# Activation used for the retention gate in the paired "r"/"b" chunk epilogue (done_rb)

A Trainium2 kernel in Tile, reviewed for correctness before it was run.

## The reference

~~~python
import jax
import jax.numpy as jnp
from jax import lax
import numpy as np
D_MODEL = 2048
BATCH = 1
SEQ = 256
DEPTH = 1
RET_HEADS = 4
RET_DV = D_MODEL // RET_HEADS
RET_DK = RET_DV // 2
RET_CHUNK = 256
RET_THETA = 10000.0
ATT_HEAD_DIM = 64
ATT_HEADS = D_MODEL // ATT_HEAD_DIM
ATT_KV_HEADS = ATT_HEADS // 8
WINDOW = 128
ATT_BLOCK = WINDOW
ROPE_THETA = 500000.0
ROPE_DIM = ATT_HEAD_DIM // 4
D_FF = ((-(-8 * D_MODEL // 3) + 255) // 256) * 256
DEEPNORM_ALPHA = (2.0 * DEPTH) ** 0.25
DEEPNORM_BETA = (8.0 * DEPTH) ** -0.25
LN_EPS = 1e-5
GN_EPS = 1e-5
kernel_name = 'hybrid_retention_swa_sink_deepnorm'
def _in_proj_sizes():
    return (RET_HEADS * RET_DK, RET_HEADS * RET_DK, RET_HEADS * RET_DV, RET_HEADS * RET_DV,
            ATT_HEADS * ATT_HEAD_DIM, ATT_KV_HEADS * ATT_HEAD_DIM, ATT_KV_HEADS * ATT_HEAD_DIM,
            D_MODEL, D_MODEL)
def _in_proj_scales():
    b = DEEPNORM_BETA
    return (1.0, 1.0, b, 1.0, 1.0, 1.0, b, 1.0, 1.0)
def layer_norm(x, g, b):
    xf = x.astype(jnp.float32)
    mu = jnp.mean(xf, axis=-1, keepdims=True)
    var = jnp.mean(jnp.square(xf - mu), axis=-1, keepdims=True)
    return ((xf - mu) * lax.rsqrt(var + LN_EPS)).astype(x.dtype) * g + b
def rotary_tables(positions, inv_freq, dtype):
    ang = positions.astype(jnp.float32)[..., None] * inv_freq
    return (jnp.cos(ang)[:, :, None, :].astype(dtype),
            jnp.sin(ang)[:, :, None, :].astype(dtype))
def apply_rotary(x, cos, sin):
    x1, x2 = jnp.split(x, 2, axis=-1)
    return jnp.concatenate([x1 * cos - x2 * sin, x2 * cos + x1 * sin], axis=-1)
def retention_branch(q, k, v, g, gn_g, gn_b, positions):
    bsz, seq, nh, dk = q.shape
    dv = v.shape[-1]
    inv_freq = 1.0 / (RET_THETA ** jnp.linspace(0.0, 1.0, dk // 2, dtype=jnp.float32))
    cos, sin = rotary_tables(positions, inv_freq, q.dtype)
    q = apply_rotary(q, cos, sin) * (dk ** -0.5)
    k = apply_rotary(k, cos, sin)
    log_gamma = jnp.log(1.0 - jnp.exp2(-5.0 - jnp.arange(nh, dtype=jnp.float32)))
    c = RET_CHUNK
    n = seq // c
    qc = q.reshape(bsz, n, c, nh, dk)
    kc = k.reshape(bsz, n, c, nh, dk)
    vc = v.reshape(bsz, n, c, nh, dv)
    idx = jnp.arange(c, dtype=jnp.float32)
    diff = idx[:, None] - idx[None, :]
    intra_decay = jnp.where(diff >= 0.0,
                            jnp.exp(log_gamma[:, None, None] * jnp.maximum(diff, 0.0)), 0.0)
    s = jnp.einsum('bnchd,bnmhd->bnhcm', qc, kc) * intra_decay.astype(q.dtype)
    inner = jnp.einsum('bnhcm,bnmhe->bnche', s, vc)
    k_decay = jnp.exp(log_gamma[:, None] * (c - 1.0 - idx)[None, :])
    q_decay = jnp.exp(log_gamma[:, None] * (idx + 1.0)[None, :])
    chunk_decay = jnp.exp(log_gamma * c)[None, :, None, None]
    kv = jnp.einsum('bnmhd,hm,bnmhe->nbhde', kc.astype(jnp.float32), k_decay,
                    vc.astype(jnp.float32))
    def step(state, kv_chunk):
        return state * chunk_decay + kv_chunk, state
    _, prev = lax.scan(step, jnp.zeros(kv.shape[1:], jnp.float32), kv)
    cross = jnp.einsum('bnchd,hc,nbhde->bnche', qc.astype(jnp.float32), q_decay, prev)
    y = (inner.astype(jnp.float32) + cross).reshape(bsz, seq, nh, dv)
    mu = jnp.mean(y, axis=-1, keepdims=True)
    var = jnp.mean(jnp.square(y - mu), axis=-1, keepdims=True)
    y = ((y - mu) * lax.rsqrt(var + GN_EPS)).reshape(bsz, seq, nh * dv).astype(v.dtype)
    y = y * gn_g + gn_b
    return jax.nn.silu(g) * y
def sliding_window_sink_attention(q, k, v, sinks, positions):
    bsz, seq, hq, d = q.shape
    hkv = k.shape[2]
    grp = hq // hkv
    inv_freq = 1.0 / (ROPE_THETA ** (jnp.arange(0, ROPE_DIM, 2, dtype=jnp.float32) / ROPE_DIM))
    cos, sin = rotary_tables(positions, inv_freq, q.dtype)
    q = jnp.concatenate([apply_rotary(q[..., :ROPE_DIM], cos, sin), q[..., ROPE_DIM:]], axis=-1)
    k = jnp.concatenate([apply_rotary(k[..., :ROPE_DIM], cos, sin), k[..., ROPE_DIM:]], axis=-1)
    bq = ATT_BLOCK
    n = seq // bq
    qb = q.reshape(bsz, n, bq, hkv, grp, d)
    kb = k.reshape(bsz, n, bq, hkv, d)
    vb = v.reshape(bsz, n, bq, hkv, d)
    kpad = jnp.zeros_like(kb[:, :1])
    vpad = jnp.zeros_like(vb[:, :1])
    kw = jnp.concatenate([jnp.concatenate([kpad, kb[:, :-1]], axis=1), kb], axis=2)
    vw = jnp.concatenate([jnp.concatenate([vpad, vb[:, :-1]], axis=1), vb], axis=2)
    s = jnp.einsum('bnqhgd,bnkhd->bnhgqk', qb, kw).astype(jnp.float32) * (d ** -0.5)
    qi = jnp.arange(bq)[:, None]
    kj = jnp.arange(2 * bq)[None, :]
    dist = qi + bq - kj
    band = (dist >= 0) & (dist < WINDOW)
    valid = (jnp.arange(n)[:, None, None] > 0) | (kj[None] >= bq)
    mask = band[None] & valid
    s = jnp.where(mask[None, :, None, None], s, -jnp.inf)
    sink = sinks.astype(jnp.float32).reshape(hkv, grp)[:, :, None, None]
    m = jnp.maximum(jnp.max(s, axis=-1, keepdims=True), sink)
    p = jnp.exp(s - m)
    p = p / (jnp.sum(p, axis=-1, keepdims=True) + jnp.exp(sink - m))
    o = jnp.einsum('bnhgqk,bnkhd->bnqhgd', p.astype(v.dtype), vw)
    return o.reshape(bsz, seq, hq * d)
def setup_inputs(seed: int = 0) -> dict:
    key = jax.random.key(seed)
    ks = jax.random.split(key, 16)
    f32 = jnp.float32
    x = jax.random.normal(ks[0], (BATCH, SEQ, D_MODEL), f32)
    start = jax.random.randint(ks[1], (BATCH, 1), 0, 1024, dtype=jnp.int32)
    positions = start + jnp.arange(SEQ, dtype=jnp.int32)[None, :]
    sizes = _in_proj_sizes()
    scales = _in_proj_scales()
    seg_keys = jax.random.split(ks[2], len(sizes))
    w_in = jnp.concatenate(
        [jax.random.normal(sk, (DEPTH, D_MODEL, sz), f32) * (D_MODEL ** -0.5 * sc)
         for sk, sz, sc in zip(seg_keys, sizes, scales)], axis=-1)
    ret_gn_g = 1.0 + 0.02 * jax.random.normal(ks[3], (DEPTH, RET_HEADS * RET_DV), f32)
    ret_gn_b = 0.02 * jax.random.normal(ks[4], (DEPTH, RET_HEADS * RET_DV), f32)
    att_sinks = 0.5 * jax.random.normal(ks[5], (DEPTH, ATT_HEADS), f32)
    w_out = jax.random.normal(ks[6], (DEPTH, D_MODEL, D_MODEL), f32) * (D_MODEL ** -0.5 * DEEPNORM_BETA)
    ln1_g = 1.0 + 0.02 * jax.random.normal(ks[7], (DEPTH, D_MODEL), f32)
    ln1_b = 0.02 * jax.random.normal(ks[8], (DEPTH, D_MODEL), f32)
    w_gate = jax.random.normal(ks[9], (DEPTH, D_MODEL, D_FF), f32) * (D_MODEL ** -0.5 * DEEPNORM_BETA)
    w_up = jax.random.normal(ks[10], (DEPTH, D_MODEL, D_FF), f32) * (D_MODEL ** -0.5 * DEEPNORM_BETA)
    w_down = jax.random.normal(ks[11], (DEPTH, D_FF, D_MODEL), f32) * (D_FF ** -0.5 * DEEPNORM_BETA)
    ln2_g = 1.0 + 0.02 * jax.random.normal(ks[12], (DEPTH, D_MODEL), f32)
    ln2_b = 0.02 * jax.random.normal(ks[13], (DEPTH, D_MODEL), f32)
    return {'x': x, 'positions': positions, 'w_in': w_in, 'ret_gn_g': ret_gn_g,
            'ret_gn_b': ret_gn_b, 'att_sinks': att_sinks, 'w_out': w_out,
            'ln1_g': ln1_g, 'ln1_b': ln1_b, 'w_gate': w_gate, 'w_up': w_up,
            'w_down': w_down, 'ln2_g': ln2_g, 'ln2_b': ln2_b}
def reference(x, positions, w_in, ret_gn_g, ret_gn_b, att_sinks, w_out, ln1_g, ln1_b,
              w_gate, w_up, w_down, ln2_g, ln2_b):
    bsz, seq, _ = x.shape
    splits = np.cumsum(_in_proj_sizes())[:-1].tolist()
    h = x
    for l in range(DEPTH):
        proj = h @ w_in[l]
        rq, rk, rv, rg, aq, ak, av, gate_a, gate_b = jnp.split(proj, splits, axis=-1)
        ret = retention_branch(rq.reshape(bsz, seq, RET_HEADS, RET_DK),
                               rk.reshape(bsz, seq, RET_HEADS, RET_DK),
                               rv.reshape(bsz, seq, RET_HEADS, RET_DV),
                               rg, ret_gn_g[l], ret_gn_b[l], positions)
        att = sliding_window_sink_attention(aq.reshape(bsz, seq, ATT_HEADS, ATT_HEAD_DIM),
                                            ak.reshape(bsz, seq, ATT_KV_HEADS, ATT_HEAD_DIM),
                                            av.reshape(bsz, seq, ATT_KV_HEADS, ATT_HEAD_DIM),
                                            att_sinks[l], positions)
        merged = jax.nn.sigmoid(gate_a) * ret + jax.nn.sigmoid(gate_b) * att
        h = layer_norm(DEEPNORM_ALPHA * h + merged @ w_out[l], ln1_g[l], ln1_b[l])
        ffn = (jax.nn.silu(h @ w_gate[l]) * (h @ w_up[l])) @ w_down[l]
        h = layer_norm(DEEPNORM_ALPHA * h + ffn, ln2_g[l], ln2_b[l])
    return h
_drawn_inputs = setup_inputs
def setup_inputs(seed=0):
    import zlib
    import numpy as np
    out = dict(_drawn_inputs(seed))
    spreads = {}
    factors = {'ret_gn_g': 28.672,
     'ret_gn_b': 27.774,
     'att_sinks': 60.668,
     'ln1_g': 7.593,
     'ln1_b': 7.7,
     'ln2_g': 8.407,
     'ln2_b': 8.045}
    for name, (base, spread) in spreads.items():
        noise = np.random.default_rng([zlib.crc32(name.encode()), seed]).standard_normal(out[name].shape)
        drawn = base * np.exp(spread * noise) if base else spread * noise
        out[name] = jnp.asarray(drawn.astype(out[name].dtype))
    for name, factor in factors.items():
        out[name] = (out[name] * factor).astype(out[name].dtype)
    return out
~~~

## The kernel before

This version passed the check below.

Parts that the change does not touch are left out, as marked.

~~~python
import math
from contextlib import ExitStack
import numpy as np
import concourse.bass as bass
import concourse.tile as tile
from concourse import mybir
F32 = mybir.dt.float32
F32R = mybir.dt.float32r
I32 = mybir.dt.int32
AF = mybir.ActivationFunctionType
ALU = mybir.AluOpType
RIGHT = "right"
P = 128
SEQ = 256
DM = 2048
DFF = 5632
C = 512
KT = DM // P
KB = 4
KS = 4
HD = 64
NSPL = 3
NSPL0 = 3
NWARM = 3
TD = 14
CP = 1
NQ = 3
NX = 2
PG = 4
NGEN = 3
PC = 2
NH = 32
NKV = 4
RH = 4
ALPHA = 2.0 ** 0.25
EPS = 1e-5
NEG = -3.0e38
TWO_PI = 2.0 * math.pi
PI_LO = 3.1415925
FREQ_HEX = (
# ... lines 41 to 53 left out
NFR = 136
LINE = 64
NFL = 160
XT = 2
# ... lines 58 to 84 left out
def layer_kernel(ctx, tc, a, out):
    nc = tc.nc
    PS = bass.MemoryType.PSUM
    const = ctx.enter_context(tc.tile_pool(name="const", bufs=1))
    edge = ctx.enter_context(tc.tile_pool(name="edge", bufs=1, side=RIGHT))
    edge.tile([P, 24], F32, name="edge")
    rawp = ctx.enter_context(tc.tile_pool(name="raw", bufs=3))
    spl = ctx.enter_context(tc.tile_pool(name="spl", bufs=NSPL))
    psc = ctx.enter_context(ExitStack())
    psp = {}
    def banks(*kinds):
        psc.close()
        psp.clear()
        for nm, nb in kinds:
            psp[nm] = psc.enter_context(tc.tile_pool(name=nm, bufs=nb, space=PS, reuse_waits="tile"))
    SPLIT = (("acc", 4), ("tr", 2), ("mx", 2))
    banks(*SPLIT)
    def bank(kind, shape):
        if "all" in psp:
            return psp["all"].tile(shape, F32, name="bank")
        return psp[kind].tile(shape, F32, name=kind)
    small = ctx.enter_context(tc.tile_pool(name="small", bufs=4))
# ... lines 107 to 130 left out
    class Chunk:
        def __init__(self, src, nk, lhs, done, sizes=None, order=None, wide=False):
# ... lines 133 to 144 left out
            ns = len(self.steps)
            self.order = order(ns) if order else [(i, (0, 1)) for i in range(ns)]
            self.raw = {}
            self.hl = {}
# ... lines 149 to 155 left out
        def slot(self, i):
            if self.extra(i):
                return "spx", XT
            return ("spl", NSPL) if self.src is not None else ("spl0", NSPL0)
        def dma(self, b):
            k, n = self.blocks[b]
# ... lines 162 to 165 left out
            r = rawp.tile([P, KB, C], F32, name="raw")
            if n == KB:
                nc.sync.dma_start(out=r, in_=self.src[k // KB])
            else:
                o = k % KB
                nc.sync.dma_start(out=r[:, 0:n], in_=self.src[k // KB][:, o:o + n])
            self.raw[b] = r
        def cast(self, i):
            k, m, b, o = self.steps[i]
            r = self.raw[b][:, o:o + m]
            if self.src is None:
                h = ini.tile([P, max(XS), C], F32R, name="wh1", bufs=NSPL0)
                l = ini.tile([P, max(XS), C], F32R, name="wl1", bufs=NSPL0)
            elif self.extra(i):
                h = sc["spx"].tile([P, KS, C], F32R, name="wh2")
                l = sc["spx"].tile([P, KS, C], F32R, name="wl2")
            else:
                h = spl.tile([P, KS, C], F32R, name="wh")
                l = spl.tile([P, KS, C], F32R, name="wl")
# ... lines 185 to 211 left out
    class PairChunk:
        FORM = {"R": (("P1", "A11", 0), ("C11", "A12", 1), ("C12", "S4", 2)),
                "T": (("P5", "S1", 0), ("P7", "S3", 1), ("P6", "S2", 2), ("C21", "A22", 3))}
        def __init__(self, src, seq, lhs, lhs_s, mid, done, quiet=False):
# ... lines 216 to 218 left out
            self.need = {}
            for b, (kind, kp) in enumerate(seq):
                for u in ("RT" if kind == "S" else "s"):
                    self.steps.append((u, kp, b))
                    for p, _ in self.parts(u, kp):
# ... lines 224 to 239 left out
        def slot(self, i):
            return ("sp2", 1) if self.steps[i][0] == "T" else ("spl", NSPL)
        def dma(self, b):
            r = rawp.tile([P, KB, C], F32, name="raw")
            nc.sync.dma_start(out=r, in_=self.src[self.blocks[b][1]])
            self.raw[b] = r
        def cast(self, i):
            u, kp, b = self.steps[i]
            r = self.raw[b]
            if u == "R":
                x = sc["tp"].tile([P, 4, C], F32, name="tsum")
# ... lines 251 to 254 left out
            if u == "T":
                h = sc["sp2"].tile([P, KS, C], F32R, name="th")
                l = sc["sp2"].tile([P, KS, C], F32R, name="tl")
                r, h_, l_ = self.tsum, h, l
            else:
                h = spl.tile([P, KS, C], F32R, name="wh")
                l = spl.tile([P, KS, C], F32R, name="wl")
# ... lines 262 to 267 left out
        def mm(self, i, ts):
            u, kp, b = self.steps[i]
            wh, wl = self.hl.pop(i)
            for p, arg in self.parts(u, kp):
# ... lines 272 to 274 left out
                elif arg[1][0] == "A":
                    xh, xl = self.lhs(2 * kp + int(arg[1][2]) - 1, int(arg[1][1]) - 1)
                else:
                    xh, xl = self.lhs_s(kp, int(arg[1][1]) - 1)
                if p not in self.acc:
# ... lines 280 to 293 left out
    LOOK_B = 3
    XB = 6
    class Stream:
# ... lines 297 to 308 left out
        def ahead(self):
            while True:
                cb = self.casts[min(self.ci, len(self.casts) - 1)][2]
                while self.bi < min(len(self.blocks), cb + (LOOK_B if cb >= len(XS) - LOOK_B else XB - 1)):
                    ch, b = self.blocks[self.bi]
                    ch.dma(b)
# ... lines 315 to 342 left out
    cst = const.tile([P, LINE * -(-NC0 // LINE)], F32, name="cst")
    ident = cst[:, 0:P]
    freq = cst[:, P:NC0]
    halfpi = const.tile([P, LINE], F32, name="halfpi")[:, 0:1]
# ... lines 347 to 352 left out
    def rsqrt(dst, var):
        t = small.tile([P, 1], F32, name="rs")
        nc.vector.tensor_scalar(out=t, in0=var, scalar1=EPS, scalar2=None, op0=ALU.add)
        nc.vector.reciprocal(out=t, in_=t)
        nc.scalar.activation(out=dst, in_=t, func=AF.Sqrt)
    inp = ExitStack()
    xp = inp.enter_context(tc.tile_pool(name="xp", bufs=1))
    xh = xp.tile([P, KT, SEQ], F32R, name="xh")
    xl = xp.tile([P, KT, SEQ], F32R, name="xl")
    att = xp.tile([P, 2, DM], F32, name="att")
    st_all = xp.tile([P, RH, 384], F32, name="st_all")
    xsc = ExitStack()
    xa = xsc.enter_context(tc.tile_pool(name="xa", bufs=1))
    msk = xa.tile([P, RH * 384 + 256], F32, name="msk")
    dmask = msk[:, 0:RH * 384].rearrange("p (h c) -> p h c", h=RH)
    bmask = msk[:, RH * 384:]
    sinks = xa.tile([P, LINE], F32, name="sinks")[:, 0:NH]
    cosr = xa.tile([P, 2, NFL], F32, name="cosr")[:, :, 0:NFR]
    sinr = xa.tile([P, 2, NFL], F32, name="sinr")[:, :, 0:NFR]
    sinn = xa.tile([P, 2, NFL], F32, name="sinn")[:, :, 0:NFR]
    kT = xa.tile([P, NKV, SEQ], F32, name="kT")
    kvt = xa.tile([P, 2, C], F32, name="kvt")
    isc = ExitStack()
    ini = isc.enter_context(tc.tile_pool(name="ini", bufs=1))
    warm = ini.tile([P, P + C], F32, name="warm")
# ... lines 378 to 382 left out
    XS = [1, 1, 1, 1, 2, 2, 2, 2, 2, 2]
    xraw = {}
    def x_dma(b):
        k = sum(XS[:b])
        r = ini.tile([P, max(XS), SEQ + C], F32, name="xraw", bufs=XB)
        nc.sync.dma_start(out=r[:, 0:XS[b]], in_=a["xw"][:, k:k + XS[b]])
        xraw[b] = r
        if b == 2:
            nc.scalar.dma_start(out=cst[:, 0:NC0], in_=a["consts"][:, 0:NC0])
            xraw["pos"] = xa.tile([P, LINE], I32, name="posi")[:, 0:2]
# ... lines 393 to 401 left out
    def tables():
# ... lines 403 to 411 left out
        posf = xa.tile([P, LINE], F32, name="posf")[:, 0:2]
# ... lines 413 to 432 left out
        for i, cc in enumerate((c20, c8, c4)):
# ... lines 434 to 437 left out
            if hi is None:
                hi = t
            else:
                nc.vector.tensor_add(out=hi, in0=hi, in1=t)
            yield
# ... lines 443 to 454 left out
        nc.vector.scalar_tensor_tensor(out=tmp, in0=hi, scalar=-1.0, in1=hi, op0=ALU.mult, op1=ALU.max)
        nc.scalar.activation(out=sinr, in_=hi, func=AF.Sin)
        nc.scalar.activation(out=sinn, in_=hi, func=AF.Sin, scale=-1.0)
        nc.scalar.activation(out=cosr, in_=tmp, func=AF.Sin, scale=-1.0, bias=halfpi)
        yield
    def rot_small(x16, t, n):
        sh = [P, n, 2, 8]
        t1 = ap_.tile([P, n, 2, 8], F32, name="ra")
        t2 = ap_.tile([P, n, 2, 8], F32, name="rb")
# ... lines 464 to 481 left out
    def akv_bg():
        for t in range(2):
            rot_small(kvt[:, t, 0:256].rearrange("p (h d) -> p h d", d=HD)[:, :, 0:16].rearrange("p h (a b) -> p h a b", a=2), t, NKV)
            kd = ap_.tile([P, NKV, 2, HD], F32, name="kd")
            kv_ = kvt[:, t, 0:256].rearrange("p (h d) -> p h d", d=HD)
            for u in range(2):
                nc.vector.tensor_copy(out=kd[:, :, u], in_=kv_)
            yield
            ps = transpose4([kd[:, g].rearrange("p a d -> p (a d)") for g in range(NKV)])
            yield
            nc.scalar.copy(out=kT[:, :, t * P:(t + 1) * P], in_=ps)
            yield
    def done_aq(ch, t, g):
        q = ap_.tile([P, C], F32, name="q", bufs=4)
        nc.scalar.copy(out=q, in_=ch.acc[t])
        Job(attention(g, t, q), [jobs["akv"]])
    def attention(g, t, q):
        for _ in range(3 * t):
            yield
        rot_small(q.rearrange("p (h d) -> p h d", d=HD)[:, :, 0:16].rearrange("p h (a b) -> p h a b", a=2), t, 8)
        yield
        ps = transpose4([q[:, i * P:(i + 1) * P] for i in range(4)])
        yield
        qT = ap_.tile([P, 4, P], F32, name="qT")
        nc.scalar.copy(out=qT, in_=ps)
        yield
        nk = t + 1
        W = nk * P
        per = C // W
        sm = ap_.tile([P, 8, W], F32, name="sm")
        mx = small.tile([P, 8], F32, name="mx8")
        sums = small.tile([P, 8], F32, name="sums")
        mk = bmask[:, P:2 * P] if t == 0 else bmask
        for j in range(4 // per):
            sps = [bank("mx", [P, per, W]) for _ in range(2)]
            hs = [(j * 2 * per + 2 * i + u, u, i) for i in range(per) for u in range(2)]
            for h, u, i in hs:
                nc.tensor.matmul(sps[u][:, i], lhsT=qT[u * HD:(u + 1) * HD, h // 2], rhs=kT[u * HD:(u + 1) * HD, g, 0:W], start=True, stop=True)
            yield
            for h, u, i in hs:
                nc.vector.tensor_tensor_reduce(out=sm[:, h], in0=sps[u][:, i], in1=mk, scale=HD ** -0.5,
                                               scalar=sinks[:, g * 8 + h:g * 8 + h + 1],
                                               op0=ALU.add, op1=ALU.max, accum_out=mx[:, h:h + 1])
        es = small.tile([P, 8], F32, name="es")
        nc.vector.tensor_sub(out=es, in0=sinks[:, g * 8:g * 8 + 8], in1=mx)
        nm = small.tile([P, 8], F32, name="nm")
        nc.vector.tensor_scalar(out=nm, in0=mx, scalar1=-1.0, scalar2=None, op0=ALU.mult)
        nc.scalar.activation(out=es, in_=es, func=AF.Exp)
        for h in range(8):
            nc.scalar.activation(out=sm[:, h], in_=sm[:, h], func=AF.Exp, bias=nm[:, h:h + 1], accum_out=sums[:, h:h + 1])
            if h == 3:
                yield
        nc.vector.tensor_add(out=sums, in0=sums, in1=es)
        nc.vector.reciprocal(out=sums, in_=sums)
        yield
        po = bank("mx", [P, 8, HD])
        per = 4 // nk
        for j in range(8 // per):
            ps = transpose4([sm[:, j * per + i, b * P:(b + 1) * P] for i in range(per) for b in range(nk)])
            yield
            pT = ap_.tile([P, 4, P], F32, name="pT")
            nc.scalar.copy(out=pT, in_=ps)
            yield
            for i in range(per):
                h = j * per + i
                for b in range(nk):
                    nc.tensor.matmul(po[:, h], lhsT=pT[:, i * nk + b], rhs=kvt[:, b, 256 + g * HD:256 + (g + 1) * HD],
                                     start=b == 0, stop=b == nk - 1)
        yield
        nc.vector.tensor_mul(out=att[:, t, g * C:(g + 1) * C].rearrange("p (h d) -> p h d", d=HD), in0=po,
                             in1=sums.unsqueeze(2).broadcast_to([P, 8, HD]))
    rT = {}
    def done_rqk(ch, t, which, pair):
        if t == 0:
            rT[which] = ap_.tile([P, 4, SEQ], F32, name=f"r{which}T", bufs=1)
        dst = rT[which]
        r = ap_.tile([P, 2, 2, P], F32, name="rt", bufs=4)
        t2 = ap_.tile([P, 2, 2, P], F32, name="rt2", bufs=2)
        x = ch.acc[t].rearrange("p (h a d) -> p h a d", h=2, a=2)
        cs = cosr[:, t, 0:P].unsqueeze(1).unsqueeze(1).broadcast_to([P, 2, 2, P])
        sp = sinr[:, t, 0:P].unsqueeze(1).broadcast_to([P, 2, P])
        sn = sinn[:, t, 0:P].unsqueeze(1).broadcast_to([P, 2, P])
        nc.vector.tensor_mul(out=r, in0=x, in1=cs)
        nc.vector.tensor_mul(out=t2[:, :, 0], in0=x[:, :, 1], in1=sn)
        nc.vector.tensor_mul(out=t2[:, :, 1], in0=x[:, :, 0], in1=sp)
        nc.vector.tensor_add(out=r, in0=r, in1=t2)
        jobs[which, t] = Job(rqk_bg(dst, t, r))
        if which == "k" and t:
            jobs["sc", pair] = Job(scores(rT["q"], rT["k"], pair), [jobs[w, u] for w in "qk" for u in range(2)])
    def rqk_bg(dst, t, r):
        rf = r.rearrange("p h a d -> p (h a) d")
        ps = transpose4([rf[:, i] for i in range(4)])
        yield
        nc.scalar.copy(out=dst[:, :, t * P:(t + 1) * P], in_=ps)
        yield
    def scores(qT, kTt, pair):
        for i in range(2):
            h = pair * 2 + i
            ps = bank("mx", [P, 384])
            for d in range(2):
                nc.tensor.matmul(ps[:, 0:256], lhsT=kTt[:, i * 2 + d, 0:P], rhs=qT[:, i * 2 + d, :], start=d == 0, stop=d == 1)
            for d in range(2):
                nc.tensor.matmul(ps[:, 256:384], lhsT=kTt[:, i * 2 + d, P:SEQ], rhs=qT[:, i * 2 + d, P:SEQ], start=d == 0, stop=d == 1)
            yield
            nc.vector.tensor_mul(out=st_all[:, h], in0=ps, in1=dmask[:, h])
            yield
    sl = {}
    def head(j):
        v = gp.tile([P, 2, C], F32, name="v")
        gg = gp.tile([P, C], F32, name="gg")
        gb = gp.tile([P, C], F32, name="gb")
        nc.sync.dma_start(out=gg, in_=bcast_cols(a["gn_g"], j * C, C))
        nc.sync.dma_start(out=gb, in_=bcast_cols(a["gn_b"], j * C, C))
        y = gp.tile([P, 2, C], F32, name="y")
        sl[j] = (y, v, gg, gb)
    def done_rv(ch, t, j):
        if t == 0:
            head(j)
        y, v, gg, gb = sl[j]
        nc.scalar.copy(out=v[:, t], in_=ch.acc[t])
        if t:
            jobs["y", j] = Job(inner(j, v, y, gg, gb), [jobs["sc", j // 2]])
    def inner(j, v, y, gg, gb):
        for t in range(2):
            ps = bank("mx", [P, C])
            nc.tensor.matmul(ps, lhsT=st_all[:, j, t * P:(t + 1) * P], rhs=v[:, 0], start=True, stop=t == 0)
            if t:
                nc.tensor.matmul(ps, lhsT=st_all[:, j, 256:384], rhs=v[:, 1], start=False, stop=True)
            yield 1
            bs = small.tile([P, 6], F32, name="bs")
            mv = small.tile([P, 2], F32, name="mv")
            rs = small.tile([P, 1], F32, name="rsd")
            nc.vector.bn_stats(out=bs, in_=ps)
            nc.vector.bn_aggr(out=mv, in_=bs)
            rsqrt(rs, mv[:, 1:2])
            yield 1
            nc.vector.scalar_tensor_tensor(out=y[:, t], in0=ps, scalar=mv[:, 0:1], in1=gg, op0=ALU.subtract, op1=ALU.mult)
            yield
            nc.vector.scalar_tensor_tensor(out=y[:, t], in0=y[:, t], scalar=rs, in1=gb, op0=ALU.mult, op1=ALU.add)
            yield
    def gate(ch, t, j, kind):
        sg = gp.tile([P, C], F32, name="sg", bufs=4)
        nc.scalar.activation(out=sg, in_=ch.acc[t], func=AF.Sigmoid)
        if kind == "r":
            nc.vector.tensor_mul(out=sg, in0=sg, in1=ch.acc[t])
        sgs[t] = sg
        if t:
            jobs["y", j] = Job(gate_bg(j, kind, sl[j][0], list(sgs)), [jobs["y", j]])
    sgs = [None, None]
    def gate_bg(j, kind, y, sgs):
        cols = slice(j * C, (j + 1) * C)
        for t in range(2):
            if kind == "b":
                nc.vector.tensor_mul(out=sgs[t], in0=sgs[t], in1=att[:, t, cols])
                nc.vector.tensor_add(out=y[:, t], in0=y[:, t], in1=sgs[t])
                yield
                ps = transpose4([y[:, t, i * P:(i + 1) * P] for i in range(4)])
                yield 1
                tk = slice(t * P, (t + 1) * P)
                split_evict(mh[:, j * 4:j * 4 + 4, tk], ml[:, j * 4:j * 4 + 4, tk], ps)
                yield
            else:
                nc.vector.tensor_mul(out=y[:, t], in0=y[:, t], in1=sgs[t])
                yield
    def mids(ch):
        tp, acc = sc["tp"], ch.acc
        s1 = tp.tile([P, C], F32, name="s1")
        vx = tp.tile([P, C], F32, name="vx")
        w = tp.tile([P, C], F32, name="w")
        x5 = tp.tile([P, C], F32, name="x5")
        nc.scalar.copy(out=s1, in_=acc["P1"])
        nc.vector.tensor_add(out=vx, in0=s1, in1=acc["P6"])
        nc.vector.tensor_add(out=w, in0=vx, in1=acc["P5"])
        nc.vector.tensor_add(out=vx, in0=vx, in1=acc["P7"])
        nc.vector.tensor_add(out=x5, in0=vx, in1=acc["P5"])
        ev["t"] = (s1, vx, w, x5)
    def done_va(ch, j):
        acc = ch.acc
        s1, vx, w, x5 = ev["t"]
        head(j)
        y, v, gg, gb = sl[j]
        nc.vector.tensor_add(out=v[:, 0], in0=s1, in1=acc["C11"])
        nc.vector.tensor_add(out=w, in0=w, in1=acc["C12"])
        nc.vector.tensor_add(out=v[:, 1], in0=vx, in1=acc["C21"])
        nc.vector.tensor_add(out=x5, in0=x5, in1=acc["C22"])
        sg = [gp.tile([P, C], F32, name="sg", bufs=4) for _ in range(2)]
        nc.scalar.activation(out=sg[0], in_=w, func=AF.Sigmoid)
        nc.scalar.activation(out=sg[1], in_=x5, func=AF.Sigmoid)
        jobs["y", j] = Job(inner(j, v, y, gg, gb), [jobs["sc", j // 2]])
        jobs["y", j] = Job(gate_bg(j, "a", y, sg), [jobs["y", j]])
    def done_rb(ch, j):
        acc = ch.acc
        s1, vx, w, x5 = ev["t"]
        nc.vector.tensor_add(out=s1, in0=s1, in1=acc["C11"])
        nc.vector.tensor_add(out=w, in0=w, in1=acc["C12"])
        nc.vector.tensor_add(out=vx, in0=vx, in1=acc["C21"])
        nc.vector.tensor_add(out=x5, in0=x5, in1=acc["C22"])
        for kind, xs in (("r", (s1, vx)), ("b", (w, x5))):
            sg = [gp.tile([P, C], F32, name="sg", bufs=4) for _ in range(2)]
            for t in range(2):
                nc.scalar.activation(out=sg[t], in_=xs[t], func=AF.Sigmoid)
                if kind == "r":
                    nc.vector.tensor_mul(out=sg[t], in0=sg[t], in1=xs[t])
            jobs["y", j] = Job(gate_bg(j, kind, sl[j][0], sg), [jobs["y", j]])
    def pair_seq(n, nkp=KT // 2):
        sq = []
        for kp in range(n):
            sq += [("S", kp), ("s", n + kp)]
        return sq + [("s", kp) for kp in range(2 * n, nkp)]
    def lhs_xs(kp, i):
        return xsum[0][:, i, kp], xsum[1][:, i, kp]
    xsum = []
    ev = {}
    sc = {}
    win = a["w_in"]
    def inchunk(i, done):
        stream.add(Chunk([win[i - 1, b] for b in range(KT // KB)] if i else None, KT, lhs_x, done, sizes=None if i else XS))
    n = 0
    inchunk(n, done_akv); n += 1
    mark_0 = len(stream.steps) - 1
    for g in range(NKV):
        inchunk(n, lambda ch, t, g=g: done_aq(ch, t, g)); n += 1
    for pr in range(2):
        inchunk(n, lambda ch, t, pr=pr: done_rqk(ch, t, "q", pr)); n += 1
        inchunk(n, lambda ch, t, pr=pr: done_rqk(ch, t, "k", pr)); n += 1
    mark_a = len(stream.steps) + 3
    inchunk(n, lambda ch, t: done_rv(ch, t, 0)); n += 1
    inchunk(n, lambda ch, t: gate(ch, t, 0, "a")); n += 1
    mark_g = len(stream.steps)
    for i in range(7):
        j = (i + 1) // 2
        stream.add(PairChunk([a["w_ip"][i, kp] for kp in range(KT // 2)], pair_seq(NX), lhs_x, lhs_xs, mids,
                             lambda ch, j=j, f=done_va if i % 2 else done_rb: f(ch, j), quiet=True))
    mark_p = len(stream.steps)
    mark_b = mark_p + 3
    def lhs_m(k, t):
        return mh[:, k, t * P:(t + 1) * P], ml[:, k, t * P:(t + 1) * P]
    def stagger(keep):
        def f(ns):
            lo = range(ns - keep, ns)
            return [(i, (0, 1)) for i in range(ns - keep)] + [(i, (0,)) for i in lo] + [(i, (1,)) for i in lo]
        return f
    def stagger_first(keep):
        def f(ns):
            lo = range(keep)
            return [(i, (0,)) for i in lo] + [(i, (1,)) for i in lo] + [(i, (0, 1)) for i in range(keep, ns)]
        return f
    def norm(t):
        mv = small.tile([P, 2], F32, name="mv")
        rs = small.tile([P, 1], F32, name="rsd")
        nc.vector.bn_aggr(out=mv, in_=sc["stats"][:, t])
        rsqrt(rs, mv[:, 1:2])
        return mv, rs
    def ln(t, g, b, cols, mv, rs):
        z = sc["hres"][:, t, cols]
        nc.vector.scalar_tensor_tensor(out=z, in0=z, scalar=mv[:, 0:1], in1=g[:, cols], op0=ALU.subtract, op1=ALU.mult)
        nc.vector.scalar_tensor_tensor(out=z, in0=z, scalar=rs, in1=b[:, cols], op0=ALU.mult, op1=ALU.add)
    def ln1(t):
        hres, hh, hl = sc["hres"], sc["hh"], sc["hl"]
        mv, rs = norm(t)
        tk = slice(t * P, (t + 1) * P)
        for c in range(4):
            ln(t, gains["ln1_g"], gains["ln1_b"], slice(c * C, (c + 1) * C), mv, rs)
            for _ in range(1 if c else 4):
                yield
            ps = transpose4([hres[:, t, (c * 4 + i) * P:(c * 4 + i + 1) * P] for i in range(4)], pin=True)
            yield
            split_evict(hh[:, c * 4:c * 4 + 4, tk], hl[:, c * 4:c * 4 + 4, tk], ps)
    def ln2(t):
        if t:
            wp = bank("acc", [P, C])
            for _ in range(3):
                tc.keep_in_program_order(nc.tensor.matmul(wp, lhsT=ident, rhs=gains["ln2_b"][:, 0:C], start=True, stop=True))
        mv, rs = norm(t)
        if t:
            cols = slice(CP * C, (CP + 1) * C)
            g, b, zg, ps = gains["ln2_g"], gains["ln2_b"], sc["zg"], bank("acc", [P, C])
            nm = small.tile([P, 1], F32, name="rsd")
            nc.vector.tensor_scalar(out=nm, in0=mv[:, 0:1], scalar1=-1.0, scalar2=None, op0=ALU.mult)
            dg = sc["dg"]
            nc.scalar.activation(out=dg[:, 0], in_=ident, func=AF.Copy, scale=rs)
            nc.scalar.activation(out=dg[:, 1], in_=dg[:, 0], func=AF.Copy, scale=nm)
            nc.tensor.matmul(ps, lhsT=ident, rhs=b[:, cols], start=True, stop=False)
            nc.tensor.matmul(ps, lhsT=dg[:, 0], rhs=zg, start=False, stop=False)
            nc.tensor.matmul(ps, lhsT=dg[:, 1], rhs=g[:, cols], start=False, stop=True)
            nc.scalar.copy(out=sc["hres"][:, t, cols], in_=ps)
            nc.scalar.dma_start(out=out[t * P:(t + 1) * P, cols], in_=sc["hres"][:, t, cols])
        for c in range(4):
            if t and c == CP:
                continue
            cols = slice(c * C, (c + 1) * C)
            ln(t, gains["ln2_g"], gains["ln2_b"], cols, mv, rs)
            (nc.scalar if c % 2 and not t else nc.sync).dma_start(out=out[t * P:(t + 1) * P, cols], in_=sc["hres"][:, t, cols])
    def preload_sqrt():
        t = small.tile([P, 1], F32, name="rs")
        nc.scalar.activation(out=t, in_=halfpi, func=AF.Sqrt)
    def resid(ch, t, c, scale, stats):
        hres = sc["hres"]
        cols = slice(c * C, (c + 1) * C)
        nc.vector.scalar_tensor_tensor(out=hres[:, t, cols], in0=hres[:, t, cols], scalar=scale, in1=ch.acc[t], op0=ALU.mult, op1=ALU.add)
        if stats:
            nc.vector.bn_stats(out=sc["stats"][:, t, c], in_=hres[:, t, cols])
    def done_out(ch, t, c):
        if c == 2 and t == 1:
            preload_sqrt()
        resid(ch, t, c, ALPHA, True)
        if c == 3:
            Job(ln1(t))
    for c in range(4):
        stream.add(Chunk([a["w_out"][c, b] for b in range(KT // KB)], KT, lhs_m, lambda ch, t, c=c: done_out(ch, t, c),
                         order=stagger(4) if c == 3 else None, wide=c > 1))
    mark_c = len(stream.steps)
    def lhs_h(k, t):
        return sc["hh"][:, k, t * P:(t + 1) * P], sc["hl"][:, k, t * P:(t + 1) * P]
    pTs = {}
    sgf = {}
    ujobs = []
    parts = ((0, 4), (4, 8), (8, 11))
    NS = (3, 3, 3)
    f0_of = {f: f0 for f0, f1 in parts for f in range(f0, f1)}
    ND = {f: n for (f0, f1), n in zip(parts, NS) for f in range(f0, f1)}
    def done_g(ch, t, c):
        if t == 0:
            sgf[c] = sc["fp"].tile([P, 2, C], F32, name="sg2", bufs=1)
        nc.scalar.activation(out=sgf[c][:, t], in_=ch.acc[t], func=AF.Silu)
    def done_u(ch, t, c):
        sg = sgf[c]
        nc.vector.tensor_mul(out=sg[:, t], in0=sg[:, t], in1=ch.acc[t])
        if t == 0:
            pTs[c] = (sc["pp"].tile([P, 4, SEQ], F32R, name="ph"), sc["pp"].tile([P, 4, SEQ], F32R, name="pl"))
        ujobs.append(Job(u_bg(sg, t, *pTs[c])))
        if t:
            queue_p(c, ujobs)
    def u_bg(sg, t, ph, pl):
        yield
        yield
        ps = transpose4([sg[:, t, i * P:(i + 1) * P] for i in range(4)])
        yield
        tk = slice(t * P, (t + 1) * P)
        split_evict(ph[:, :, tk], pl[:, :, tk], ps)
        yield
    def done_d(ch, t, half, c):
        if half == 2 and c == 2 and t == 1:
            preload_sqrt()
        resid(ch, t, c, 1.0 if half else ALPHA, half == 2)
        if half == 2 and c == 3:
            ln2(t)
    def mid_d(ch, part, cp):
        mids(ch)
        for i, v in enumerate(ev["t"][j] for j in (0, 2, 1, 3)):
            z = sc["hres"][:, i // 2, (2 * cp + i % 2) * C:(2 * cp + i % 2 + 1) * C]
            if part:
                nc.vector.tensor_add(out=z, in0=z, in1=v)
            else:
                nc.vector.scalar_tensor_tensor(out=z, in0=z, scalar=ALPHA, in1=v, op0=ALU.mult, op1=ALU.add)
    def done_dp(ch, part, cp):
        for t in range(2):
            for u in range(2):
                c = 2 * cp + u
                z = sc["hres"][:, t, c * C:(c + 1) * C]
                nc.vector.tensor_add(out=z, in0=z, in1=ch.acc[f"C{t + 1}{u + 1}"])
        if part == 2:
            for t in range(2):
                for c in (2 * cp, 2 * cp + 1):
                    nc.vector.bn_stats(out=sc["stats"][:, t, c], in_=sc["hres"][:, t, c * C:(c + 1) * C])
            nc.vector.tensor_mul(out=sc["zg"], in0=sc["hres"][:, 1, CP * C:(CP + 1) * C], in1=gains["ln2_g"][:, CP * C:(CP + 1) * C])
    def lhs_s(kp, i):
        return sc["sh"][:, i, kp], sc["sl"][:, i, kp]
    def psums(ph, pl, k0, n):
        yield
        yield from hsums(ph, pl, sc["psh"], sc["psl"], n, k0)
    def hsums(hh, hl, sh, sl_, n, k0=0):
        for kp in range(n):
            h2 = sc["tp"].tile([P, 2, 2, P], F32, name="s1")
            sm = sc["tp"].tile([P, 4, P], F32, name="vx")
            ks = slice(2 * kp, 2 * kp + 2)
            nc.vector.tensor_add(out=h2.rearrange("p k t c -> p k (t c)"), in0=hh[:, ks].bitcast(F32), in1=hl[:, ks].bitcast(F32))
            nc.vector.tensor_add(out=sm[:, 0], in0=h2[:, 0, 1], in1=h2[:, 1, 1])
            nc.vector.tensor_sub(out=sm[:, 1], in0=sm[:, 0], in1=h2[:, 0, 0])
            nc.vector.tensor_sub(out=sm[:, 2], in0=h2[:, 0, 1], in1=h2[:, 0, 0])
            nc.vector.tensor_sub(out=sm[:, 3], in0=h2[:, 1, 0], in1=sm[:, 1])
            split_evict(sh[:, :, k0 + kp], sl_[:, :, k0 + kp], sm)
            yield
    def mid_gu(ch):
        mids(ch)
        flush()
    def flush():
        if "u" in ev:
            f, args = ev.pop("u")
            queue_p(f, [Job(u_bg(*arg)) for arg in args])
    def queue_p(f, js):
        kp = 2 * (f - f0_of[f])
        n = min(2, ND[f] - kp)
        if n > 0:
            jobs["ps", f] = Job(psums(*pTs[f], kp, n), js)
    def done_gu(ch, f):
        acc = ch.acc
        s1, vx, w, x5 = ev["t"]
        sg = sc["fp"].tile([P, 2, C], F32, name="sg2", bufs=1)
        pTs[f] = (sc["pp"].tile([P, 4, SEQ], F32R, name="ph"), sc["pp"].tile([P, 4, SEQ], F32R, name="pl"))
        nc.vector.tensor_add(out=sg[:, 0], in0=s1, in1=acc["C11"])
        nc.scalar.activation(out=sg[:, 0], in_=sg[:, 0], func=AF.Silu)
        nc.vector.tensor_add(out=w, in0=w, in1=acc["C12"])
        nc.vector.tensor_add(out=sg[:, 1], in0=vx, in1=acc["C21"])
        nc.scalar.activation(out=sg[:, 1], in_=sg[:, 1], func=AF.Silu)
        nc.vector.tensor_mul(out=sg[:, 0], in0=sg[:, 0], in1=w)
        nc.vector.tensor_add(out=x5, in0=x5, in1=acc["C22"])
        nc.vector.tensor_mul(out=sg[:, 1], in0=sg[:, 1], in1=x5)
        ev["u"] = f, [(sg, t, *pTs[f]) for t in range(2)]
        if f + 1 in (4, 8, 11):
            flush()
    seq = pair_seq(NQ)
    for part, (f0, f1) in enumerate(parts):
        for f in range(f0, f1):
            if f == 0:
# ... lines 897 to 900 left out
                mark_u = len(stream.steps)
            else:
                stream.add(PairChunk([a["w_gu"][f - 1, kp] for kp in range(KT // 2)], seq, lhs_h, lhs_s, mid_gu,
                                     lambda ch, f=f: done_gu(ch, f)))
# ... lines 905 to 910 left out
        def lhs_ps(kp, i, f0=f0):
            assert jobs["ps", f0 + kp // 2].over
            return sc["psh"][:, i, kp], sc["psl"][:, i, kp]
        for cp in range(2 if part < 2 else 1):
            stream.add(PairChunk([a["w_dp"][cp, 2 * f0 + kp] for kp in range(nk // 2)], pair_seq(NS[part], nk // 2), lhs_p, lhs_ps,
                                 lambda ch, part=part, cp=cp: mid_d(ch, part, cp), lambda ch, part=part, cp=cp: done_dp(ch, part, cp)))
        if part == 2:
            for c in (2, 3):
                stream.add(Chunk([a["w_dl"][c - 2, b] for b in range(nk // KB)], nk, lhs_p, lambda ch, t, part=part, c=c: done_d(ch, t, part, c),
                                 order=stagger(NSPL) if c == 3 else None))
    i = 0
    for b, n in enumerate(XS):
# ... lines 923 to 930 left out
    ap_ = asc.enter_context(tc.tile_pool(name="ap", bufs=2, side=RIGHT))
# ... lines 932 to 936 left out
    mp = msc.enter_context(tc.tile_pool(name="mp", bufs=1, side=RIGHT))
    mh = mp.tile([P, KT, SEQ], F32R, name="mh")
    ml = mp.tile([P, KT, SEQ], F32R, name="ml")
    gsc = ExitStack()
    xq = gsc.enter_context(tc.tile_pool(name="xq", bufs=1))
    xsum[:] = [xq.tile([P, 4, NX, P], F32R, name=nm) for nm in ("xsh", "xsl")]
    sc["tp"] = gsc.enter_context(tc.tile_pool(name="tp", bufs=1))
    sc["sp2"] = gsc.enter_context(tc.tile_pool(name="sp2", bufs=1))
    gp = gsc.enter_context(tc.tile_pool(name="gp", bufs=1, side=RIGHT))
# ... lines 946 to 955 left out
    fp = fsc.enter_context(tc.tile_pool(name="fp", bufs=2))
    hp = fsc.enter_context(tc.tile_pool(name="hp", bufs=1))
    gsc = ExitStack()
    gn = gsc.enter_context(tc.tile_pool(name="gn", bufs=1))
    sc["spx"] = gsc.enter_context(tc.tile_pool(name="spx", bufs=XT))
    sc["fp"] = fp
    sc["hres"] = hp.tile([P, 2, DM], F32, name="hres")
    sc["hh"] = hp.tile([P, KT, SEQ], F32R, name="hh")
    sc["hl"] = hp.tile([P, KT, SEQ], F32R, name="hl")
    sc["sh"] = hp.tile([P, 4, NQ, P], F32R, name="sh")
    sc["sl"] = hp.tile([P, 4, NQ, P], F32R, name="sl")
    sc["stats"] = hp.tile([P, 2, 4, 8], F32, name="stats1")[:, :, :, 0:6]
    nc.sync.dma_start(out=sc["hres"], in_=a["x"].rearrange("(t p) d -> p t d", p=P))
    gains = {}
    for nm in ("ln1_g", "ln1_b"):
        gains[nm] = gn.tile([P, DM], F32, name=nm)
# ... lines 972 to 976 left out
    sc["pp"] = ppc.enter_context(tc.tile_pool(name="pp", bufs=4, side=RIGHT))
    sc["tp"] = ppc.enter_context(tc.tile_pool(name="tp", bufs=1, side=RIGHT))
    sc["sp2"] = ppc.enter_context(tc.tile_pool(name="sp2", bufs=1, side=RIGHT))
    pq = ppc.enter_context(tc.tile_pool(name="pq", bufs=1, side=RIGHT))
    sc["psh"] = pq.tile([P, 4, max(NS), P], F32R, name="psh")
    sc["psl"] = pq.tile([P, 4, max(NS), P], F32R, name="psl")
# ... lines 983 to 985 left out
    sc["stats"] = hp.tile([P, 2, 4, 8], F32, name="stats2")[:, :, :, 0:6]
    stream.run(mark_e, PC)
    for nm, tg in (("ln2_g", "hh"), ("ln2_b", "hl")):
        gains[nm] = hp.tile([P, DM], F32, name=tg)
        nc.sync.dma_start(out=gains[nm], in_=bcast_cols(a[nm], 0, DM))
    sc["zg"] = hp.tile([P, C], F32, name="sh")
    sc["dg"] = hp.tile([P, 2, P], F32, name="sl")
# ... lines 993 to 1027 left out
def kernel(**inputs):
# ... lines 1029 to 1053 left out
    aps = {n: nc.dram_tensor("in_" + n, v.shape, mybir.dt.from_np(v.dtype), kind="ExternalInput").ap() for n, v in arrays.items()}
    out = nc.dram_tensor("out_h", (SEQ, DM), F32, kind="ExternalOutput").ap()
# ... lines 1056 to 1061 left out
~~~

## The change

The epilogue of the paired chunks that carry the retention gate and the second merge gate formed silu(g) as a ScalarE sigmoid followed by a VectorE multiply. The change asks ScalarE for `AF.Silu` directly on the "r" half and keeps `AF.Sigmoid` on the "b" half. This removes two VectorE instructions per `done_rb` call, so VectorE has more room for evacuations and background jobs. The value passed to `gate_bg` is meant to be the same.

~~~diff
--- before.py
+++ after.py
@@ -678,11 +678,9 @@
         nc.vector.tensor_add(out=x5, in0=x5, in1=acc["C22"])
         for kind, xs in (("r", (s1, vx)), ("b", (w, x5))):
             sg = [gp.tile([P, C], F32, name="sg", bufs=4) for _ in range(2)]
             for t in range(2):
-                nc.scalar.activation(out=sg[t], in_=xs[t], func=AF.Sigmoid)
-                if kind == "r":
-                    nc.vector.tensor_mul(out=sg[t], in0=sg[t], in1=xs[t])
+                nc.scalar.activation(out=sg[t], in_=xs[t], func=AF.Silu if kind == "r" else AF.Sigmoid)
             jobs["y", j] = Job(gate_bg(j, kind, sl[j][0], sg), [jobs["y", j]])
     def pair_seq(n, nkp=KT // 2):
         sq = []
         for kp in range(n):
~~~

## The check

The check is the build for the chip, then a run in the instruction-level simulator with its race detector on. The run must end, and the outputs must be finite and agree with the reference within bounds. The ways it can end:

A. it passes
B. a data race: two accesses to the same memory (SBUF, PSUM or DRAM) that nothing orders, a PSUM bank conflict among them
C. a semaphore race: a wait that different increments can meet, or an increment or clear that is not ordered with a wait and can change what the wait sees
D. deadlock or hang: instructions wait on each other for ever, whether the build finds the cycle, the simulator stops, or the run times out
E. NaN or inf turns up in an output or on the way
F. wrong values: finite, but they differ from the reference by more than the check allows
G. a read of memory that was never written or still holds another tile's data, or an access out of bounds
H. the build refuses the kernel: no space, an operand or instruction that the hardware rules do not allow, or a check of the builder such as low-precision accumulation
I. the chip stops the program with an error

## The review, before the run

**What changes.** `done_rb` is chosen for even `i` by `f=done_va if i % 2 else done_rb` over `range(7)`. It therefore runs four times, for j = 0..3. Each call issued four sigmoids and two VectorE multiplies. It now issues two Silu and two Sigmoid activations and no multiply, so eight VectorE instructions disappear and none is added.

**Mathematics.** The reference has `jax.nn.silu(g) * y`. For kind "r", `gate_bg` takes its `else` branch, `tensor_mul(out=y[:, t], in0=y[:, t], in1=sgs[t])`, so `sg` must hold g·sigmoid(g). Silu gives exactly that. For kind "b" it must hold the plain sigmoid, and the conditional keeps it. The precedence of `AF.Silu if kind == "r" else AF.Sigmoid` is right because it is a keyword value. The inputs are unchanged: `(s1, vx)` are C11 and C21, the two token halves of the first column block, and `(w, x5)` are the second.

**Is Silu available and accurate enough?** The earlier version already uses it in `done_g` (PSUM source) and in `done_gu` (`func=AF.Silu`, SBUF source, F32). Both feed the final output through the FFN, and that version passed. Here g is about unit normal, since x is normal and `w_in` is scaled by `D_MODEL ** -0.5`. Neither overflow nor saturation arises.

**Table sets.** Silu may lie in a different set from Sigmoid. The Trainium skill's ScalarE activation page puts a switch at about 2.7 µs and says the compiler back end normally places the load before each activation that needs one. The kernel's functions (Sin, Exp, Sigmoid, Sqrt, Silu, Copy) were all present before, so no new function counts toward the eight-set limit. Extra switches cost time, not correctness.

**`sg` slots.** The tag has `bufs=4`. `done_va` takes two and `done_rb` takes four, in the same order as before. The first writer of each is still a ScalarE activation. The releasing reader is still the VectorE `tensor_mul` or `tensor_add` in `gate_bg`. Removing an intermediate VectorE read-modify-write deletes a dependency and adds no order that was not already implied, so the slot order that was satisfiable before has no new cycle.

**`tp` tiles s1, vx, w, x5 (`bufs=1`).** The last reader of `s1` and `vx` was the VectorE multiply and is now the ScalarE Silu.
- The next `mids` writes `s1` with `nc.scalar.copy`. That is a reuse on one engine, and Tile tracks it through the tile release.
- It writes `vx` with `nc.vector.tensor_add`, a cross-engine reuse ordered by a generated semaphore.
- `w` and `x5` already had exactly this pattern, with a ScalarE sigmoid as last reader and a VectorE write next.

**RAW on `s1` and `vx`.** The VectorE adds `tensor_add(out=s1, ..., in1=acc["C11"])` and `tensor_add(out=vx, ..., in1=acc["C21"])` precede the activation in program order. The old Sigmoid had the same dependency.

**RAW on `sg`.** Previously VectorE followed VectorE into `gate_bg`. Now ScalarE feeds VectorE directly, as the "b" half and `done_va` already did. `Job(..., [jobs["y", j]])` still orders the job after the earlier one on `y`.

**PSUM.** The change touches no bank. The accumulator reads are the four unchanged adds, and the Silu input is SBUF, so it adds no bank conflict and no matmul flag change.

**Shapes, dtypes and writes.** All operands are `[P, C]` F32 in SBUF. Each `sg[t]` is written in full before any read. For kind "r", `sg` is no longer updated in place, which only simplifies the lifetime. A Silu from SBUF to SBUF with F32 operands already builds in `done_gu`.

**Hand-written semaphores.** The code shown has none, so no counts move.

**Least trusted place.** This is the schedule around the single-buffered `tp` tiles and the four `sg` slots. ScalarE may now pay table switches between "r" and "b", which shifts the order of ready work. The generators and job dependencies are fixed in Python, so the shift can change time but not the dependency graph.

Chances: A 95%, B 1%, C 0.5%, D 1%, E 0.3%, F 1.2%, G 0.3%, H 0.5%, I 0.2%.

Forecast: A

## The result

The version passed the check.

## An earlier try

An earlier version of this change deadlocked:

~~~text
DeadlockException: Deadlock detected!
Tile sm_796 (needed by I-830, InstCustomDveAnt from kernel.py::525) is waiting for a slot of tag 'sm' (without tag= or offset=, a tile's tag is its name) of pool 'ap' (bufs=2); all of that tag's slots are held by sm_659, sm_747.
Tile mx_790 (needed by I-883, InstMatmult from kernel.py::551) is waiting for a slot of tag 'mx' (without tag= or offset=, a tile's tag is its name) of pool 'mx' (bufs=2); all of that tag's slots are held by mx_799, mx_800.
Tile tr_887 (needed by I-888, InstMatmult from kernel.py::474) is waiting for a slot of tag 'tr' (without tag= or offset=, a tile's tag is its name) of pool 'tr' (bufs=2); all of that tag's slots are held by tr_805, tr_806.
Tile q_1171 (needed by I-1172, InstTensorCopy from kernel.py::496) is waiting for a slot of tag 'q' (without tag= or offset=, a tile's tag is its name) of pool 'ap' (bufs=4); all of that tag's slots are held by q_1169, q_649, q_944, q_946.
Tile rt_1949 (needed by I-1951, InstTensorTensor from kernel.py::567) is waiting for a slot of tag 'rt' (without tag= or offset=, a tile's tag is its name) of pool 'ap' (bufs=4); all of that tag's slots are held by rt_1438, rt_1444, rt_1701, rt_1707.
[cut]
~~~

From that version to this one:

~~~diff
--- before.py
+++ after.py
@@ -506,27 +506,24 @@
         nc.scalar.copy(out=qT, in_=ps)
         yield
         nk = t + 1
         W = nk * P
         per = C // W
         sm = ap_.tile([P, 8, W], F32, name="sm")
         mx = small.tile([P, 8], F32, name="mx8")
         sums = small.tile([P, 8], F32, name="sums")
         mk = bmask[:, P:2 * P] if t == 0 else bmask
-        groups = []
         for j in range(4 // per):
-            sps = [bank("tr" if j else "mx", [P, per, W]) for _ in range(2)]
+            sps = [bank("mx", [P, per, W]) for _ in range(2)]
             hs = [(j * 2 * per + 2 * i + u, u, i) for i in range(per) for u in range(2)]
             for h, u, i in hs:
                 nc.tensor.matmul(sps[u][:, i], lhsT=qT[u * HD:(u + 1) * HD, h // 2], rhs=kT[u * HD:(u + 1) * HD, g, 0:W], start=True, stop=True)
-            groups.append((sps, hs))
-        yield
-        for sps, hs in groups:
+            yield
             for h, u, i in hs:
                 nc.vector.tensor_tensor_reduce(out=sm[:, h], in0=sps[u][:, i], in1=mk, scale=HD ** -0.5,
                                                scalar=sinks[:, g * 8 + h:g * 8 + h + 1],
                                                op0=ALU.add, op1=ALU.max, accum_out=mx[:, h:h + 1])
         es = small.tile([P, 8], F32, name="es")
         nc.vector.tensor_sub(out=es, in0=sinks[:, g * 8:g * 8 + 8], in1=mx)
         nm = small.tile([P, 8], F32, name="nm")
         nc.vector.tensor_scalar(out=nm, in0=mx, scalar1=-1.0, scalar2=None, op0=ALU.mult)
         nc.scalar.activation(out=es, in_=es, func=AF.Exp)
@@ -676,21 +673,19 @@
         acc = ch.acc
         s1, vx, w, x5 = ev["t"]
         nc.vector.tensor_add(out=s1, in0=s1, in1=acc["C11"])
         nc.vector.tensor_add(out=w, in0=w, in1=acc["C12"])
         nc.vector.tensor_add(out=vx, in0=vx, in1=acc["C21"])
         nc.vector.tensor_add(out=x5, in0=x5, in1=acc["C22"])
         for kind, xs in (("r", (s1, vx)), ("b", (w, x5))):
             sg = [gp.tile([P, C], F32, name="sg", bufs=4) for _ in range(2)]
             for t in range(2):
-                nc.scalar.activation(out=sg[t], in_=xs[t], func=AF.Sigmoid)
-                if kind == "r":
-                    nc.vector.tensor_mul(out=sg[t], in0=sg[t], in1=xs[t])
+                nc.scalar.activation(out=sg[t], in_=xs[t], func=AF.Silu if kind == "r" else AF.Sigmoid)
             jobs["y", j] = Job(gate_bg(j, kind, sl[j][0], sg), [jobs["y", j]])
     def pair_seq(n, nkp=KT // 2):
         sq = []
         for kp in range(n):
             sq += [("S", kp), ("s", n + kp)]
         return sq + [("s", kp) for kp in range(2 * n, nkp)]
     def lhs_xs(kp, i):
         return xsum[0][:, i, kp], xsum[1][:, i, kp]
     xsum = []
~~~

## Why

The version differs from a passing one only inside `done_rb`, so what needs explaining is whether that small swap keeps the numbers and the slot order.

**Values.** `gate_bg` with kind "r" takes its `else` branch, `nc.vector.tensor_mul(out=y[:, t], in0=y[:, t], in1=sgs[t])`. That branch needs g·sigmoid(g), which Silu gives. With kind "b" it multiplies `sgs[t]` by `att`, so it needs the plain sigmoid, and `func=AF.Silu if kind == "r" else AF.Sigmoid` keeps that.

Three slips would each leave finite wrong values (none run):
- Silu for both kinds would scale the attention gate by its own input.
- Silu with the old multiply left in would give g²·sigmoid(g).
- Sigmoid with the multiply dropped would lose the factor g.

The agreement with the reference also shows that Silu from SBUF F32 works here in the simulator. `done_gu` already used that form.

**Slots.** Each `sg` tile is still first written by a ScalarE activation, in the same code order, and still released by VectorE in `gate_bg`. `sg` has `bufs=4`. One `done_rb` call asks for four and a preceding `done_va` for two, as before. No tile call and no `yield` moved. Two VectorE instructions per call went away, over four calls (i = 0, 2, 4, 6).

**Single-buffered `s1`, `vx`.** Their last reader is now a ScalarE activation. `w` and `x5` already ended that way, and Tile orders the next `mids` writes behind it (`s1` is rewritten by ScalarE itself, `vx` by VectorE).

**The earlier try.** It kept sigmoid plus multiply and changed `attention`, so it does not test the Silu. It shows how tight that part is. For t = 1, W = 256 and per = 2, so there are two score groups. The try wrote both groups before any reduction: two `mx` banks, then two `tr` banks. With `bufs=2` each, that is every slot of both tags.

The printed numbers fit if tiles and instructions share one counter. `sm_796`, two small tiles, `mx_799` and `mx_800`, four matmuls, `tr_805` and `tr_806` follow the code of one trip, call it B. Just before it, `mx_790`, one `tr` tile and four transposes fit the `po` step of an older trip, A.

In code order B's score matmuls come first. Then comes I-830, the first reduction printed, which writes `sm_796`. Then come I-883 (A's `po` matmul) and I-888 (a transpose, four matmuls later, as A's next loop step would give).
- I-830 waits for an `sm` slot, both held by `sm_659` and `sm_747`, one of which A would own.
- A frees its `sm` only after its remaining transposes, and I-888 waits for a `tr` slot held by `tr_805` and `tr_806`.
- Those banks, and the `mx` pair that I-883 waits for, are freed only by B's reductions, which start at I-830.

The `q` and `rt` lines fit work stuck behind this.

In the passing version scores take only `mx`, and each group is reduced before the next is written. Transposes therefore keep their two `tr` banks.

**Not settled.** For t = 1 the try changed the second group's bank tag, put both groups' matmuls before any reduction and removed a `yield`, all together. No run separates them. B's scores can still hold both `mx` banks while an older trip needs one for `po`, so safety also rests on how jobs are interleaved, and that code is left out. The log is cut as well.

## On a chip

The Trainium skill's page "ScalarE: Activation LUTs" says that results are table approximations and that a function missing from the active set gives a wrong, smooth result without a fault; the back end normally places the loads. The simulator pass does not show the chip's accuracy for Silu on this gate, nor whether the alternation of Silu and Sigmoid costs table loads, since nothing shown says that the two share a set.

## The review in hindsight

The forecast of A was right. The deciding step was reading the consumer: kind "r" takes the `else` branch of `gate_bg`, so Silu replaces sigmoid-and-multiply exactly, while "b" keeps the sigmoid. The second was the slot argument: the `sg` tiles keep the same first writer, the same releasing reader and the same order, so the change adds no new wait for an `sg` slot. The VectorE reader in `gate_bg` now depends on ScalarE directly, an order that the multiply already implied. Naming `w` and `x5` as existing examples of a ScalarE last reader closed the `tp` reuse.

The "least trusted place" was put at the `tp` tiles and `sg` slots. That fits the changed lines. The earlier try shows that `attention` has tight slots too, which this change leaves as it was in the passing version.

## What to carry to other kernels

When an activation-plus-multiply is folded into one activation, read the consumer of each branch to see which value it expects, then check whether every tile keeps its first writer, its releasing reader and its place in code order. Where a last reader moves to another engine, as for `s1` and `vx` here, check what the tile's next writer waits for. When instead a step is regrouped so that several PSUM tiles are written before any is read, count the slots of each tag against `bufs`. Then ask whether the reader's own output tile waits on an older trip that still needs one of those tags. The earlier try here filled both two-slot tags in one step and deadlocked.
